# A change to a kernel

A Trainium2 kernel in raw Bass. Each change is traced through the code before it is run; then its result is given, and at the end why.

## The inputs

From the reference program:

~~~python
D_MODEL = 1024
BATCH = 1
SEQ = 512
DEPTH = 1
HEAD_DIM = 64
ATTN_SCALE = HEAD_DIM ** -0.5
SWA_Q_HEADS = 8
SWA_KV_HEADS = 2
SWA_GROUP = SWA_Q_HEADS // SWA_KV_HEADS
SWA_WINDOW = 128
SWA_BLOCK = 128
MOBA_HEADS = 8
MOBA_BLOCK = 256
MOBA_TOPK = 3
MOBA_Q_CHUNK = 32
NUM_BUCKETS = 32
MAX_EXACT = NUM_BUCKETS // 2
MAX_DISTANCE = 2048
N_ATTN_HEADS = SWA_Q_HEADS + MOBA_HEADS
SWA_Q_W = SWA_Q_HEADS * HEAD_DIM
SWA_KV_W = SWA_KV_HEADS * HEAD_DIM
MOBA_W = MOBA_HEADS * HEAD_DIM
N_BRANCHES = 2
IN_WIDTHS = (SWA_Q_W, SWA_KV_W, SWA_KV_W, MOBA_W, MOBA_W, MOBA_W, D_MODEL, D_MODEL)
IN_TOTAL = SWA_Q_W + 2 * SWA_KV_W + 3 * MOBA_W + N_BRANCHES * D_MODEL
D_FF = 4 * D_MODEL
N_MOD = 6
RMS_EPS = 1e-6
DEPTH_2 = 2
N_EVEN = (DEPTH_2 + 1) // 2
N_ODD = DEPTH_2 // 2
MIX_W = D_MODEL
A_WIDTH = MIX_W // 2
A_GROUPS = 8
A_GDIM = A_WIDTH // A_GROUPS
CHUNK = 128
B_WIDTH = MIX_W // 2
B_HEADS = 8
B_HDIM = B_WIDTH // B_HEADS
QBLOCK = 128
C_HEADS = 4
C_V = MIX_W // C_HEADS
def setup_inputs(seed=0):
    out = dict(first_inputs(seed))
    for name, value in second_inputs(seed + 1).items():
        if name != "x":
            out[name + "_2"] = value
    return out
def setup_inputs(seed=0):
    import zlib
    import numpy as np
    out = dict(_drawn_inputs(seed))
    spreads = {}
    factors = {'norm1_g': 7.591,
     'norm2_g': 2.879,
     'attn_sinks': 64.0,
     'sg_ln_g_2': 4.029,
     'sg_ln_b_2': 8.0,
     'sb_q_norm_g_2': 6.675,
     'sb_k_norm_g_2': 6.704,
     'od_conv_b_2': 8.0,
     'od_i_b_2': 64.0,
     'od_out_norm_g_2': 3.662}
    for name, (base, spread) in spreads.items():
        noise = np.random.default_rng([zlib.crc32(name.encode()), seed]).standard_normal(out[name].shape)
        drawn = base * np.exp(spread * noise) if base else spread * noise
        out[name] = jnp.asarray(drawn.astype(out[name].dtype))
    for name, factor in factors.items():
        out[name] = (out[name] * factor).astype(out[name].dtype)
    return out
~~~

## The kernel

This version passes the check below. Parts that the changes do not touch are left out, as marked.

~~~python
import itertools
from contextlib import ExitStack
import numpy as np
import concourse.bass as bass
from concourse import mybir
P = 128
S = 512
KT = 8
F32 = mybir.dt.float32
F32R = mybir.dt.float32r
ALU = mybir.AluOpType
ACT = mybir.ActivationFunctionType
AX = mybir.AxisListType.X
NEG = -1.0e30
EPS = 1e-6
NRAW = 4
NHL = 3
# ... lines 18 to 33 left out
FAST = (("m0", 0), ("m0", 1), ("m0", 2), ("m0", 3), ("m1", 0), ("m1", 1), ("m1", 2), ("m1", 3), ("m2", 0), ("m2", 1), ("m2", 2), ("m2", 3))
# ... lines 35 to 38 left out
PBANKS = {0: XB, 1: KB2, 2: XB, 4: YB, 3: XB, 6: YB, 5: XB}
FRESH = (0, 4)
XREAD, YREAD = {0: 0, 2: 1, 3: 2, 5: 3}, {4: 0, 6: 1}
QUARTER = {0: (0, 0), 1: (0, 0), 2: (0, 1), 4: (1, 1), 3: (1, 1), 6: (0, 1), 5: (1, 0)}
TURNED = (("m0", 3), ("m1", 3))
TURNS = ((0, 0), (1, 1), (0, 1), (1, 0))
# ... lines 45 to 48 left out
BEFORE_READ = {2: 6, 3: 4, 4: 3, 6: 2, 0: 0, 5: 5}
def chunk_plan():
# ... lines 51 to 62 left out
    def mlp(tag):
        out = []
        for b in range(4):
            ins = [(tag + "i", 8 * b + n) for n in range(8)]
            if (tag, b) not in FAST:
                out += ins + [(tag + "o", 8 * b + n) for n in range(8)]
                continue
            ins = [ins[n] for n in FF]
            q = [(tag + "b", 10 * b + m) for m in range(10)]
            early = [(tag + "b", 10 * b + m) for m in range(10, 14)] if (tag, b + 1) in FAST else []
            if (tag, b) == ("m0", 0):
                out += ins[:6] + q[:4] + ins[6:7] + q[4:6] + ins[7:] + q[6:] + early
            elif (tag, b - 1) in FAST:
# ... lines 76 to 88 left out
    plan += mlp("m2")
    return plan
TAGS = ("m0", "m1", "m2")
# ... lines 92 to 98 left out
def ring_plan():
    turn, free, fast = {}, {}, False
    at, used, last, tail = 0, [0] * NRAW, [None] * NRAW, 0
    for key in PLAN:
        q = quarter(key)
        if key in PARK or (q is not None and q < 6):
            if q == 5:
                free[key], last[NRAW - 1] = last[NRAW - 1], key
            continue
        if key[0][2:] == "i" and block_of(key) in FAST:
# ... lines 109 to 113 left out
        at = slot + 1
# ... lines 115 to 118 left out
def split_plan():
    out = []
    for key in PLAN:
        if key[0] == "ada" or quarter(key) is not None:
            continue
        out.append(key)
        tag, blk = key[0][:2], key[1] // 8
        if key[0][2:] == "i" and (tag, blk) in FAST and key[1] % 8 == FF[7]:
# ... lines 127 to 129 left out
SPLITS = split_plan()
NO = {key: n for n, key in enumerate(SPLITS)}
ADAS = [key for key in PLAN if key[0] == "ada"]
FB = {f: n for n, f in enumerate(FAST)}
FTAGS = [t for t in TAGS if (t, 2) in FAST]
# ... lines 135 to 158 left out
ADDED = {"m0": 0, "m1": 16, "m2": 24}
# ... lines 160 to 166 left out
def count_lo(tag, i):
    return count(tag, i) + 8 * sum(f < (tag, i // 8) for f in FAST)
def read_done(f, p, tt):
    if p in XREAD:
        return "xr", 8 * FB[f] + 2 * XREAD[p] + tt + 1
    return "yr", 4 * FB[f] + 2 * YREAD[p] + tt + 1
def kept_done(tag, tt):
    return "kr", 2 * FTAGS.index(tag) + tt + 1
def split_of(tag, blk, p, c):
    return NO[tag + "p", 14 * blk + 2 * p + c]
# ... lines 177 to 182 left out
def splits_at(tag, blk, c):
    if (tag, blk) == ("m0", 0):
        return c in (0, 2, 3, 6, 7)
    return c > 0 or (tag, blk - 1) in FAST
# ... lines 187 to 214 left out
def build(nc, W, X, CV, PAR, CON, OH, BAND, LNG, LNB, SGB, SGW, RB, OUT):
    scr = nc.dram_tensor("bias_scratch", (16, 640), F32)
    with ExitStack() as ctx:
        def sb(name, shape, dt=F32):
            return ctx.enter_context(nc.sbuf_tensor(name, shape, dt))
        sem = Sems(lambda name: ctx.enter_context(nc.semaphore(name)))
        A, B = [[sb(f"R{b}{p}", [P, KT, S], F32R) for p in "hl"] for b in range(2)]
        F, G = A, B
        WH = sb("WH", [P, NHL, 1024], F32R)
        WL = sb("WL", [P, NHL, 1024], F32R)
        RAW = sb("RAW", [P, NRAW, 1024])
        XT = sb("XT", [P, KT, S])
# ... lines 227 to 233 left out
        NS = sb("NS", [P, 8, 8])
# ... lines 235 to 240 left out
        def ps(b, lo=0, hi=S):
            return PSB[b][:, lo:hi]
# ... lines 243 to 248 left out
        def blocks(ap, n):
            return ap.rearrange("p (a b) -> p a b", a=n)
        def bcast(ap, n):
            return bass.AP(ap.tensor, ap.offset, [ap.ap[0], [0, n], ap.ap[1]])
        def part_of(tag, row, col, tt):
            if tag == "m2":
                at = 256 * row + 128 * tt
                return XT[:, 4 * col:4 * col + 4, at:at + 128]
            return blocks(Z[2 * row + col][:, 512 * tt:512 * tt + 512], 4)
        def spread_col(col, n):
            return bass.AP(col.tensor, col.offset, [col.ap[0], [0, n]])
# ... lines 260 to 274 left out
        nrs = NS[:, 7, 0:4]
# ... lines 276 to 292 left out
        ar.at = at0
        stay1, PTE = ar.take(1280), ar.take(2, 1280)
        ar.at = at0 + 3840
# ... lines 296 to 305 left out
        ar.at = at0
# ... lines 307 to 352 left out
        def slot(n):
            if n in ASIDE:
                return [t[:, 2 * (n - 3):2 * (n - 3) + 2, :].rearrange("p a b -> p (a b)") for t in B]
            return WH[:, n % NHL, :], WL[:, n % NHL, :]
        def slot_free(n):
            return 0 if n < 7 else {7: 2, 8: 3, 9: 1}.get(n, n - NHL + 1)
        def sync(e):
            for i in range(len(PLAN)):
                key = PLAN[i]
                if i == 2:
                    for k in range(0, KT, 2):
                        e.dma_start(XT[:, k:k + 2, :].rearrange("p k s -> p (k s)"),
                                    X[:, S * k:S * k + 2 * S]).then_inc(sem[f"d_x{k}"], 16)
                (tag, blk), q = block_of(key), quarter(key)
                if q is not None and q < 5 and (tag, blk - 1) in FAST:
                    e.wait_ge(sem["w_lo"], split_of(tag, blk - 1, (3, 4, 5)[q // 2], q % 2) + 1)
# ... lines 369 to 372 left out
                    e.wait_ge(sem["br_lo"], 8)
                elif q == 4 and tag == "m0":
                    e.wait_ge(sem["shift"], 4)
                elif q == 0:
                    e.wait_ge(sem["ol"], 8)
                before = BEFORE.get(key)
                if before is not None:
                    if before[0] == "ada":
                        e.wait_ge(sem["ada"], ADA_NO[before] + 1)
                    elif quarter(before) == 5:
                        e.wait_ge(sem["w_lo"], split_of(*block_of(before), 5, 1) + 1)
                    elif quarter(before) in (6, 7):
                        e.wait_ge(sem["tadd"], 8 * FB[block_of(before)] + 1 + quarter(before))
                    elif quarter(before) is not None:
                        e.wait_ge(sem["w_lo"], split_of(*block_of(before), 6, before[1] % 2) + 1)
                    else:
                        e.wait_ge(sem["w_lo"], NO[before] + 1)
                    if before in EARLY_KEYS:
                        e.wait_ge(sem["shift"], 1)
                if key == PARK[8]:
                    e.wait_ge(sem["ss"], 1)
                dst, there, _ = raw(key)
                e.dma_start(dst, W[i]).then_inc(sem[there], 16)
            for p in (1, 3, 6, 5):
# ... lines 397 to 407 stand in the diff
                for name, v in free.pop(b, ()):
                    e.wait_ge(sem[name], v)
            def three(b, wh, wl, hi, lo, first, last):
                e.matmul(ps(b), wh, hi, start=first, stop=False)
                e.matmul(ps(b), wh, lo, start=False, stop=False)
                return e.matmul(ps(b), wl, hi, start=False, stop=last)
            def gemm(jobs, x, ready=None, mid=None, mid_at=5, ks=range(KT)):
                for at, k in enumerate(ks):
                    if at == mid_at and mid is not None:
                        mid()
                    for key, b, after in jobs:
                        n = NO[key]
                        s = n % NHL
                        if at == 0:
                            e.wait_ge(sem["w_lo"], n + 1)
                            open_bank(b)
                        if ready is not None:
                            e.wait_ge(sem[ready(k)[0]], ready(k)[1])
                        w = slice(128 * k, 128 * k + 128)
                        t = three(b, WH[:, s, w], WL[:, s, w], x[0][:, k, :], x[1][:, k, :], at == 0, at == KT - 1)
                        if at == KT - 1:
                            t.then_inc(sem["mm"])
                for key, b, after in jobs:
                    free[b] = (after,)
            def vgemm_part(tag, c0, c, x, banks, after):
# ... lines 433 to 435 left out
                for tt, b in enumerate(banks):
                    if c == 0:
                        open_bank(b)
                    for kk in range(2):
                        k = 2 * c + kk
                        last = k == KT - 1
                        h1, l1 = x[0][:, k, 128 * tt:128 * tt + 128], x[1][:, k, 128 * tt:128 * tt + 128]
                        wh, wl = wh_all[:, 512 * kk:512 * kk + 512], wl_all[:, 512 * kk:512 * kk + 512]
                        e.matmul(ps(b), h1, wh, start=(k == 0), stop=False)
                        e.matmul(ps(b), h1, wl, start=False, stop=False)
                        t = e.matmul(ps(b), l1, wh, start=False, stop=last)
                        if tt == 3 and kk == 1:
                            t.then_inc(sem["mm"])
# ... lines 449 to 461 left out
            def sums(i):
                e.wait_ge(sem["ssq"], SSQ[i + 1])
                open_bank(6)
                token_sums(SQ, 0).then_inc(sem["ss"])
                free[6] = (("rs", RS[i] + 1),)
            def sums_wide(i):
                e.wait_ge(sem["ssq"], SSQ[i + 1])
                open_bank(7)
                e.matmul(ps(7), cc("ones"), SQ[:], start=True, stop=True).then_inc(sem["ss"])
                free[7] = (("sqrt", NORM[i] + 1),)
            def bring(i):
                e.wait_ge(sem["rs"], RS[i] + 2)
                open_bank(7)
                spread(NS[:, i, 0:4], 7, "spr")
                free[7] = (("rb", BRING[i]),)
            def condition():
                e.wait_ge(sem["cs"], 1)
                e.wait_ge(sem["d_c"], 16)
                for half in range(2):
                    e.matmul(ps(half), orow, crow[:, 512 * half:512 * half + 512], start=True,
                             stop=True).then_inc(sem["cs"])
            def keep_busy(times):
                for _ in range(times):
# ... lines 485 to 503 stand in the diff
                    for n in ns:
                        wh, wl = slot(n)
                        if k == 0:
                            e.wait_ge(sem["w_lo"], n + 1)
                        w = slice(128 * k, 128 * k + 128)
                        t = three(n, wh[:, w], wl[:, w], A[0][:, k, :], A[1][:, k, :], k == 0, k == KT - 1)
                        if k == KT - 1:
                            t.then_inc(sem["mm"])
                            free[n] = (("qkv", n + 1),)
                for ns in ((0, 1), (2,), (3,), (4,), (5,)):
                    part(ns, 0)
                    part(ns, 1)
                for k in range(2, 7):
                    part(range(6), k)
                part((0, 1, 2), 7)
                part((3, 4, 5), 7)
                vgemm_part("vb", 0, 0, A, VBANKS, ("tok", 0))
                e.wait_ge(sem["d_oh"], 48)
                for n, (lo, hi) in enumerate(((0, 512), (512, 640))):
                    open_bank(2 + n)
                    e.matmul(PSB[2 + n][0:16, 0:hi - lo], rbt[0:32, :], oh[0:32, lo:hi],
                             start=True, stop=True).then_inc(sem["vb_ps"])
                    free[2 + n] = (("vb_sb", n + 1),)
# ... lines 527 to 571 left out
            def turn_swa(j):
                for m, (e_, half) in enumerate((e_, half) for e_ in range(2) for half in range(2)):
                    b, E = 2 + m, ERS[2 * (j % 2) + e_]
                    open_bank(b)
                    for i in (2 * half, 2 * half + 1):
                        for jj in range(1 if i == 0 else 2):
                            c0 = SPT[i] - (0 if half == 0 else SPT[2]) + 128 * jj
# ... lines 579 to 644 left out
            def merge():
                for n in range(8):
# ... lines 647 to 649 left out
                    for half in range(2):
                        b = WIDE[(2 * n + half) % 4]
                        open_bank(b)
                        for k in range(4 * half, 4 * half + 4):
# ... lines 654 to 656 left out
                            t = three(b, WH[:, s, w], WL[:, s, w], B[0][:, k, :], B[1][:, k, :], k % 4 == 0, k % 4 == 3)
                        t.then_inc(sem["mm" if half else "br_a"])
                        free[b] = (("mrg", 3 * n + 1 + half),)
# ... lines 660 to 680 left out
                t.then_inc(sem["shift"])
                free[1] = (("shift", 4),)
            def early_chunk(j, mid=None):
                gemm([(EARLY_KEYS[j], EARLY_BANKS[j], ("scaled", j + 1))], B, lambda k: ("flo", FOLD["wo"] + k + 1), mid, 6)
            def token_norm(tag, norm):
                e.wait_ge(sem["ssq"], SSQ[norm + 1])
                open_bank(6)
                token_sums(SQ, 0).then_inc(sem["tss"])
                free[6] = (("tms", 2 * STAGS.index(tag) + 1),)
            def product(tag, blk, p):
                lows = count_lo(tag, 8 * blk) - 1
                name, banks = PRODUCTS[p][0], PBANKS[p]
                pair_done = {"A11": 1, "A12": 2, "S2": 4, "S3": 3, "S1": 3, "A22": 2, "S4": 4}[name]
                kept = p == 1
                opens = (tag, blk - 1) not in FAST if kept else p in FRESH
                ends = (tag, blk + 1) not in FAST if kept else True
                chain = not kept
                for c in range(2):
                    n = split_of(tag, blk, p, c)
                    s = n % NHL
                    e.wait_ge(sem["w_lo"], n + 1)
                    e.wait_ge(sem["mlp_lo"], lows + 4 * (2 * c + 1) + pair_done)
                    for tt, b in enumerate(banks):
                        if c == 0 and tt and (tag, blk) in TURNED and p in TURN_IN:
# ... lines 705 to 718 stand in the diff
                            t.then_inc(sem["pt"])
                for tt, b in enumerate(banks):
                    if not kept:
                        free[b] = (read_done((tag, blk), p, tt),)
                    elif ends:
                        free[b] = (kept_done(tag, tt),)
            def turn_quarter(tag, n):
                row, col = TURNS[n]
                for tt in range(2):
                    name, value = (kept_done(tag, tt), read_done((tag, 3), 3, tt), read_done((tag, 3), 6, tt),
                                   read_done((tag, 3), 5, tt))[n]
                    e.wait_ge(sem[name], value)
                for half, b in enumerate(TURN_BANKS[n]):
                    open_bank(b)
                    for f in range(2):
                        for tt in range(2):
                            y = part_of(tag, row, col, tt)[:, 2 * half + f, :]
                            t = e.transpose(ps(b, 256 * f + 128 * tt, 256 * f + 128 * tt + 128), y, ident)
                    t.then_inc(sem["ytr"])
                    free[b] = (("yx", ADDED[tag] + PER_BANK[tag] * (2 * SUMMED[n] + half + 1)),)
            def turn_x(ks):
                for k in ks:
                    b = (2, 3, 6, 7)[k % 4]
                    open_bank(b)
                    for tt in range(4):
                        t = e.transpose(ps(b, 128 * tt, 128 * tt + 128), XT[:, k, 128 * tt:128 * tt + 128], ident)
                    t.then_inc(sem["ytr"])
                    free[b] = (("yx", ADDED["m2"] + k + 1),)
            def fast_block(tag, blk, x, ready, norm):
                def job(c):
                    return (tag + "i", 8 * blk + FF[c]), in_bank(tag, blk, c), ("mlp_rr", count(tag, 8 * blk + c))
                for c in range(8):
# ... lines 751 to 762 left out
                    if (tag, blk) == ("m2", 0) and 2 <= c < 6:
                        turn_x(range(2 * c - 4, 2 * c - 2))
                for p in ORDER:
                    product(tag, blk, p)
# ... lines 767 to 776 left out
            def bring_both():
                e.wait_ge(sem["rs"], RS[2] + 8)
                open_bank(7)
                spread(NS[:, 6, 0:4], 7, "spr")
                free[7] = (("rb", BRING[2]),)
                open_bank(6)
                spread(NS[:, 5, 0:4], 6, "spr")
# ... lines 784 to 950 left out
            def gate_columns():
                e.wait_ge(sem["wgs"], 1)
                open_bank(2)
                for k in range(KT):
                    g, c0 = k % 4, COLS["wg"][0] + 32 * k
                    t = e.matmul(PSB[2][32 * g:32 * g + 32, :], par[:, c0:c0 + 32], XT[:, k, :],
# ... lines 957 to 965 left out
            def odd_out():
                def part(j, ks):
                    n, b = NO["owo", j], owo_bank(j)
                    s = n % NHL
                    for k in ks:
# ... lines 971 to 975 left out
                        t = three(b, WH[:, s, w], WL[:, s, w], G[0][:, k, :], G[1][:, k, :], k == 0, k == KT - 1)
                        if k == KT - 1:
                            t.then_inc(sem["mm"])
# ... lines 979 to 1034 left out
            mlp("m2", F, lambda k: ("flo", FOLD["owo"] + k + 1), 5)
        def scalar(e):
            his = iter(range(len(SPLITS)))
            def hi(times=1):
                for n in itertools.islice(his, times):
                    src, there, value = raw(SPLITS[n])
                    e.wait_ge(sem[there], value)
                    if slot_free(n):
                        e.wait_ge(sem["mm"], slot_free(n))
# ... lines 1044 to 1047 left out
            def head_sqrt(c):
# ... lines 1049 to 1052 left out
                e.activation(blocks(wide_norm(c), 8), bass.AP(k.tensor, k.offset, [k.ap[0], k.ap[1], [0, 64]]),
# ... lines 1054 to 1063 left out
            def square(i, k, x_done):
                e.wait_ge(sem[x_done[0]], x_done[1])
                if k == 0:
                    e.activation(SQ[:], XT[:, 0, :], ACT.Square).then_inc(sem["sq"])
# ... lines 1068 to 1070 left out
                e.activation(TMP[:, k % 4, :], XT[:, k, :], ACT.Square).then_inc(sem["sq"])
            def fold(k, g, x_done, dst=F):
                e.wait_ge(sem[x_done[0]], x_done[1])
                e.activation(dst[0][:, k, :], XT[:, k, :], ACT.Identity, scale=g).then_inc(sem["fhi"])
# ... lines 1075 to 1078 left out
            def start():
# ... lines 1080 to 1087 left out
                for k in range(KT):
                    e.wait_ge(sem[f"d_x{k - k % 2}"], 16)
                    e.activation(xs[:, k, :], XT[:, k, :], ACT.Square).then_inc(sem["sq"])
# ... lines 1091 to 1104 left out
            def keep(key, dst, b, done):
                e.wait_ge(sem["mm"], NO[key] + 1)
                e.activation(dst, ps(b), ACT.Copy).then_inc(sem[done])
            def first_projections():
# ... lines 1109 to 1121 left out
                for tt in range(4):
                    if tt < 3:
                        e.wait_ge(sem["vmm"], tt + 1)
                    else:
                        e.wait_ge(sem["mm"], NO["vb", 3] + 1)
# ... lines 1127 to 1146 left out
            def pt_copies(j):
# ... lines 1148 to 1151 left out
                else:
# ... lines 1153 to 1155 left out
                    pt_copy(j, 4, PT[:, :, 1024:1280], blocks(ps(7), 2))
# ... lines 1157 to 1159 left out
            def gate_b(n, weights=False):
                keep_b = n % 2 if n < 2 else WIDE[n % 4]
                e.wait_ge(sem["mm"], NO["gb", n] + 1)
# ... lines 1163 to 1166 left out
                e.activation(XT[:, n, :], XT[:, n, :], ACT.Sigmoid).then_inc(sem["ga_s"])
            def side(n):
                name, j = SIDE[n]
                dst = {"qb": QB, "kb": KB, "ga": XT}[name][:, j, :]
# ... lines 1171 to 1214 left out
            def fast_block(tag, blk, norm):
                at, lows = FB[tag, blk], count_lo(tag, 8 * blk) - 1
                for c in range(8):
                    k, x, i = c // 2, TMP[:, c % 2, :], 8 * blk + c
                    if (tag, blk) == ("m2", 0) and 3 <= c < 7:
# ... lines 1220 to 1222 left out
                    if (tag, blk) == ("m0", 0) and c < EARLY:
                        e.wait_ge(sem["scaled"], c + 1)
                        e.wait_ge(sem["shift"], 4)
                        e.activation(x, x, ACT.Relu, bias=NS[:, 1, c:c + 1]).then_inc(sem["mlp_rr"])
                        if c == 0:
                            e.wait_ge(sem["mm"], NO[EARLY_KEYS[-1]] + 1)
                    else:
                        e.wait_ge(sem["mm"], NO[tag + "i", 8 * blk + FF[c]] + 1)
# ... lines 1231 to 1246 left out
                first = (tag, blk - 1) not in FAST and tag != "m2"
# ... lines 1248 to 1271 left out
            def late_fold(tag, at):
                k = LATE[at]
                e.wait_ge(sem["yx"], ADDED[tag] + (9 + at if tag == "m0" else 5 + at // 2))
                e.activation(F[0][:, k, :], XT[:, k, :], ACT.Identity,
                             scale=gs[:, k:k + 1] if tag == "m0" else pc("mix1", k)).then_inc(sem["fhi"])
            def final_square(at):
                k = LATE[at]
                if at == 0:
                    e.wait_ge(sem["w_lo"], split_of("m0", 3, 5, 0) + 1)
# ... lines 1281 to 1284 left out
                e.activation(TMP[:, at % 4, :] if at else SQ2, XT[:, k, :], ACT.Square,
                             scale=pc("final", k)).then_inc(sem["sqf"])
            def late_square(tag, at):
# ... lines 1288 to 1290 left out
                e.activation(dst, XT[:, LATE[at], :], ACT.Square).then_inc(sem["sq"])
            def x_rows(ks):
                for k in ks:
                    e.wait_ge(sem["ytr"], 8 * FTAGS.index("m2") + k + 1)
                    e.wait_ge(sem["flo"], FOLD["owo"] + k + 1)
                    e.activation(XT[:, k, :], ps((2, 3, 6, 7)[k % 4]), ACT.Copy).then_inc(sem["yx"])
            def first_read(tag, blk, p):
                row, col = QUARTER[p]
                for tt in range(2):
                    if tt:
                        e.wait_ge(sem["mm"], split_of(tag, blk, p, 1) + 1)
                    else:
                        e.wait_ge(sem["pt"], 7 * FB[tag, blk] + ORDER.index(p) + 1)
                    z = part_of(tag, row, col, tt)
                    y = blocks(ps(PBANKS[p][tt]), 4)
                    done = sem[read_done((tag, blk), p, tt)[0]]
                    if tag == "m0":
                        e.activation(z, y, ACT.Copy).then_inc(done)
                    else:
                        m = 2 * row + tt
                        e.wait_ge(sem["tms"], 2 * STAGS.index(tag) + 2)
                        e.activation(z, y, ACT.Copy, scale=NS[:, 3, m:m + 1]).then_inc(done)
# ... lines 1313 to 1336 left out
            def st_copies(m):
# ... lines 1338 to 1344 left out
                copy(4, PTE[:, :, 1024:1280], blocks(ps(7), 2))
# ... lines 1346 to 1353 left out
            def even():
                sqrt(NS[:, 5, 0:4], RS[2] + 1)
                sqrt(NS[:, 6, 0:4], RS[2] + 6)
# ... lines 1357 to 1362 left out
                for tt in range(4):
                    if tt < 3:
                        e.wait_ge(sem["vmm"], 3 + tt + 1)
                    else:
                        e.wait_ge(sem["mm"], NO["evg", 3] + 1)
                    e.activation(VG[:, tt, :], ps(GBANKS[tt]), ACT.Gelu_apprx_tanh,
                                 scale=NS[:, 6, tt:tt + 1]).then_inc(sem["tok"])
# ... lines 1370 to 1375 left out
                for tt in range(4):
                    if tt < 3:
                        e.wait_ge(sem["vmm"], 6 + tt + 1)
                    else:
                        e.wait_ge(sem["mm"], NO["ev", 3] + 1)
                    e.activation(VE[:, tt, :], ps(EBANKS[tt]), ACT.Identity,
                                 scale=NS[:, 6, tt:tt + 1]).then_inc(sem["tok"])
# ... lines 1383 to 1424 left out
            def v_odd(half):
                for tt in range(4):
                    if tt < 3:
                        e.wait_ge(sem["vmm"], 9 + 3 * half + tt + 1)
                    else:
                        e.wait_ge(sem["mm"], NO["ov", 4 * half + 3] + 1)
                    at = 4 * tt + 2 * half
                    e.activation(VO[:, at:at + 2, 1:257], blocks(ps((0, 1, 4, 5)[tt]), 2), ACT.Identity,
                                 scale=NS[:, 4, tt:tt + 1]).then_inc(sem["tok"])
# ... lines 1434 to 1445 left out
            def ml_squares(h):
                c = cs8[:, h % 2, :]
                for n, (tt, b, c0, v0, w) in enumerate(TILES):
                    skip = 0 if v0 else 1
                    v = v0 - 1 + skip
                    col = 20 if v0 else 16 + tt
# ... lines 1452 to 1454 left out
                    e.activation(HTR[h % 2][:, tt, v:v + w - skip], ps(b, c0 + skip, c0 + w), ACT.Square,
                                 accum_out=c[:, col:col + 1]).then_inc(sem["msq"])
# ... lines 1457 to 1468 left out
            def odd():
# ... lines 1470 to 1472 left out
                sqrt(NS[:, 4, 0:4], RS[4] + 1)
# ... lines 1474 to 1532 left out
            mlp("m2", 5)
        def vector(e):
            los, adas = iter(range(len(SPLITS))), iter(ADAS)
            def lo(times=1):
                for n in itertools.islice(los, times):
                    src, (wh, wl) = raw(SPLITS[n])[0], slot(n)
                    e.wait_ge(sem["w_hi"], n + 1)
                    e.tensor_tensor(wl, src, r32(wh), ALU.subtract).then_inc(sem["w_lo"])
            def ada():
                key = next(adas)
                j, (src, there, value) = key[1], raw(key)
                c0 = COLS["ada_b"][0] + j
                e.wait_ge(sem[there], value)
                e.tensor_tensor_reduce(src, src, CSB[:], 1.0, par[:, c0:c0 + 1], ALU.mult, ALU.add,
# ... lines 1547 to 1551 left out
            def mean_eps(i, n):
                e.wait_ge(sem["ss"], NORM[i] + 1)
                e.tensor_scalar(n, PSB[6][:, 0:4], 1.0 / 1024, EPS, ALU.mult, ALU.add).then_inc(sem["rs"])
# ... lines 1555 to 1557 left out
            def sums(i):
                mean_eps(i, NS[:, i, 0:4])
                rsqrt(i, NS[:, i, 0:4])
            def ssq(i, k):
                if k:
                    e.wait_ge(sem["sq"], 8 * i + k + 1)
                    e.wait_ge(sem["ssq"], SSQ[i] + k - 1)
                    e.tensor_tensor(SQ[:], SQ[:], TMP[:, k % 4, :], ALU.add).then_inc(sem["ssq"])
# ... lines 1566 to 1568 left out
            def fold(k, g, tag, dst=F):
                e.wait_ge(sem["fhi"], FOLD[tag] + k + 1)
                e.scalar_tensor_tensor(dst[1][:, k, :], XT[:, k, :], g, r32(dst[0][:, k, :]), ALU.mult,
                                       ALU.subtract).then_inc(sem["flo"])
            def add_x(k, b, done):
                e.tensor_tensor(XT[:, k, :], ps(b), XT[:, k, :], ALU.add).then_inc(sem[done])
            def add_gated(k, b, gate, done):
                e.scalar_tensor_tensor(XT[:, k, :], ps(b), gate, XT[:, k, :], ALU.mult, ALU.add).then_inc(sem[done])
            def start():
                def scaled(k):
                    e.wait_ge(sem["g1"], k + 1)
                    e.scalar_tensor_tensor(TMP[:, k % 4, :], XT[:, k, :], gs[:, 8 + k:9 + k], ps(7), ALU.mult,
                                           ALU.mult).then_inc(sem["nrm0"])
                def shifted_rest(k):
                    e.wait_ge(sem["h1_hi"], k + 1)
                    e.scalar_tensor_tensor(A[1][:, k, :], TMP[:, k % 4, :], mod_col(k), r32(A[0][:, k, :]), ALU.add,
# ... lines 1585 to 1588 left out
                for k in range(1, KT):
# ... lines 1590 to 1592 left out
                    e.tensor_tensor(xs[:, 0, :], xs[:, 0, :], xs[:, k, :], ALU.add).then_inc(sem["ssq"])
# ... lines 1594 to 1614 left out
            def first_projections():
                lo(2)
                e.wait_ge(sem["d_oh"], 48)
                for n, (c0, c1) in enumerate(((0, 512), (512, 640))):
                    e.wait_ge(sem["vb_ps"], n + 1)
                    e.tensor_tensor(vbias[0:16, c0:c1], PSB[2 + n][0:16, 0:c1 - c0], ohm[0:16, c0:c1],
                                    ALU.add).then_inc(sem["vb_sb"])
                lo(3)
            def softmax(j):
# ... lines 1624 to 1631 left out
                for m, (e_, i) in enumerate(tiles(j)):
# ... lines 1633 to 1639 left out
                    e.tensor_tensor_reduce(ERS[z][:, off:off + w], ps(b, c0, c0 + w), rev(e_, w), -0.125, init,
                                           ALU.add, ALU.min, sm[:, z, i:i + 1]).then_inc(sem["smx"])
            def swa_sinks(j):
                for e_, h in enumerate(heads(j)[1]):
                    z = 2 * (j % 2) + e_
                    e.wait_ge(sem["smx"], 8 * j + 8)
                    e.tensor_scalar(sm[:, z, 16:20], sm[:, z, 0:4], pc("sinks", h), None, ALU.add).then_inc(sem["dn"])
# ... lines 1647 to 1651 left out
            def swa_n(j):
# ... lines 1653 to 1655 left out
                e.tensor_tensor(m[:, :, 16:20], m[:, :, 16:20], m[:, :, 8:12], ALU.add).then_inc(sem["dn"])
# ... lines 1657 to 1689 left out
            def merge():
                for n in range(8):
# ... lines 1692 to 1696 left out
                    e.tensor_tensor(TMP[:, j, :], ps(b), XT[:, n, :], ALU.mult).then_inc(sem["mrg"])
                    e.wait_ge(sem["mm"], NO["br", n] + 1)
# ... lines 1699 to 1701 left out
                    e.tensor_tensor(TMP[:, j, :], TMP[:, j, :], TMP[:, j2, :], ALU.add).then_inc(sem["mrg"])
# ... lines 1703 to 1705 left out
                e.scalar_tensor_tensor(gs[:, 16:24], mod[:, 32:40], 1.0, par[:, n2:n2 + 8], ALU.add,
                                       ALU.mult).then_inc(sem["g2"])
                e.wait_ge(sem["g2"], 1)
                for k in range(8):
                    e.wait_ge(sem["mm"], NO["wo", k] + 1)
# ... lines 1711 to 1715 left out
            def gate_weights():
                c0, (m0, m1) = COLS["wg"][0], COLS["mix1"]
                w, g = blocks(par[:, c0:c0 + 256], 8), par[:, m0:m1]
                e.tensor_tensor(w, w, bass.AP(g.tensor, g.offset, [g.ap[0], g.ap[1], [0, 32]]),
                                ALU.mult).then_inc(sem["wgs"])
            def norm2():
# ... lines 1722 to 1724 left out
                def scaled(k):
                    if k > 3:
                        e.wait_ge(sem["h2_lo"], k - 3)
                    e.scalar_tensor_tensor(TMP[:, k % 4, :], XT[:, k, :], gs[:, 16 + k:17 + k], SQ[:], ALU.mult,
                                           ALU.mult).then_inc(sem["nrm1"])
                def shifted_rest(k):
                    e.wait_ge(sem["h2_hi"], k + 1)
                    e.scalar_tensor_tensor(F[1][:, k, :], TMP[:, k % 4, :], mod_col(24 + k), r32(F[0][:, k, :]),
                                           ALU.add, ALU.subtract).then_inc(sem["h2_lo"])
# ... lines 1734 to 1741 left out
                e.tensor_scalar(NS[:, 1, 0:EARLY], PSB[1][:, 0:EARLY], 1.0 / 32, None, ALU.mult).then_inc(sem["shift"])
                cf, cm = COLS["final"][0], COLS["mix0"][0]
                e.tensor_tensor(gs[:, 0:8], par[:, cf:cf + 8], par[:, cm:cm + 8], ALU.mult)
            def t_add(tag, blk, name, c):
# ... lines 1746 to 1749 left out
                    e.wait_ge(sem[f"park{2 + c}"], 32 + 16 * (at + 1))
                    e.tensor_tensor(b12, b12, b11, ALU.subtract).then_inc(sem["tadd"])
                elif name == "T2":
                    e.wait_ge(sem[f"park{4 + c}"], 32 + 16 * (at + 1))
                    e.wait_ge(sem["tadd"], 8 * at + 1 + c)
                    e.tensor_tensor(TX[c], TX[c], b12, ALU.subtract).then_inc(sem["tadd"])
                elif name == "T3":
                    e.wait_ge(sem["tadd"], 8 * at + 3 + c)
                    e.wait_ge(sem["w_lo"], split_of(tag, blk, 0, c) + 1)
                    e.tensor_tensor(b11, TX[c], b11, ALU.subtract).then_inc(sem["tadd"])
                else:
                    e.wait_ge(sem["tadd"], 8 * at + 5 + c)
                    e.wait_ge(sem["w_lo"], split_of(tag, blk, 2, c) + 1)
                    b21 = raw((tag + "b", 10 * blk + 6 + c))[0]
                    e.tensor_tensor(TX[c], b21, TX[c], ALU.subtract).then_inc(sem["tadd"])
            def y_add(tag, row, col, tt, b, done):
                z, y = part_of(tag, row, col, tt), blocks(ps(b), 4)
                if tag == "m0":
                    e.tensor_tensor(z, y, z, ALU.add).then_inc(done)
                else:
                    m = 2 * row + tt
                    e.wait_ge(sem["tms"], 2 * STAGS.index(tag) + 2)
                    e.scalar_tensor_tensor(z, y, NS[:, 3, m:m + 1], z, ALU.mult, ALU.add).then_inc(done)
# ... lines 1773 to 1778 stand in the diff
                        e.wait_ge(sem["pt"], 7 * FB[tag, blk] + ORDER.index(p) + 1)
                    before = (tag, blk if p in (3, 6) else blk - 1)
                    if before in FAST:
                        name, value = read_done(before, BEFORE_READ[p], tt)
                        e.wait_ge(sem[name], value)
# ... lines 1784 to 1789 stand in the diff
                        e.wait_ge(sem["mm"], split_of(tag, blk, 1, 1) + 1)
                    else:
                        e.wait_ge(sem["pt"], 7 * FB[tag, blk] + 2)
                    e.wait_ge(sem["xr"], read_done((tag, blk), 0, tt)[1])
                    y_add(tag, 0, 0, tt, KB2[tt], sem["kr"])
            def fast_block(tag, blk, norm):
                at, lows = FB[tag, blk], count_lo(tag, 8 * blk) - 1
                adds = (tag, blk - 1) in FAST or tag == "m2"
                x0, x1, x2, x3 = [TMP[:, n, :] for n in range(4)]
                a11, a21, a12, a22 = x0[:, 0:256], x0[:, 256:512], x1[:, 0:256], x1[:, 256:512]
                def h_lo(name, k, m, src):
                    e.wait_ge(sem["mlp_hi"], lows + 4 * k + m)
                    e.tensor_tensor(combo(name, False, k), src, r32(combo(name, True, k)),
                                    ALU.subtract).then_inc(sem["mlp_lo"])
                for c in range(8):
                    i, k, did = 8 * blk + c, c // 2, 16 * at + 4 * (c // 2)
                    if (tag, blk) == ("m0", 0) and c < EARLY:
                        e.wait_ge(sem["h2_lo"], KT)
                        e.wait_ge(sem["mm"], NO[EARLY_KEYS[c]] + 1)
                        e.tensor_tensor(TMP[:, c % 2, :], ps(EARLY_BANKS[c]), SQ[:], ALU.mult).then_inc(sem["scaled"])
                    if splits_at(tag, blk, c):
                        lo()
                    e.wait_ge(sem["mlp_sq"], count(tag, i))
# ... lines 1813 to 1824 left out
                    else:
                        e.tensor_tensor(x2[:, 256:512], a21, a22, ALU.add).then_inc(sem["hs"])
# ... lines 1827 to 1840 left out
                for s in range(1, 14):
                    if turned and s in (10, 12):
# ... lines 1843 to 1847 left out
                        continue
# ... lines 1849 to 1856 left out
                    elif s == 4 and (tag, blk + 1) not in FAST:
# ... lines 1858 to 1860 left out
                if turned:
# ... lines 1862 to 1869 left out
                    for at in range(1, 8):
                        e.wait_ge(sem["sq"], 8 * i + at + 1)
                        e.wait_ge(sem["ssq"], SSQ[i] + at - 1)
                        e.tensor_tensor(SQ[:], SQ[:], TMP[:, at % 4, :], ALU.add).then_inc(sem["ssq"])
                    if tag == "m0":
                        lo(2)
                        for at in range(1, 8):
# ... lines 1877 to 1879 left out
                            e.tensor_tensor(SQ2, SQ2, TMP[:, at % 4, :], ALU.add).then_inc(sem["ssqf"])
# ... lines 1881 to 1883 left out
            def quarter_sum(tag, n):
                row, col = TURNS[n]
                for half, b in enumerate(TURN_BANKS[n]):
                    f = 4 * col + 2 * half
                    e.wait_ge(sem["ytr"], 8 * FTAGS.index(tag) + 2 * n + half + 1)
                    if tag == "m0":
                        for d in range(2):
                            x = XT[:, f + d, 256 * row:256 * row + 256]
                            e.scalar_tensor_tensor(x, ps(b, 256 * d, 256 * d + 256), mod_col(40 + f + d), x, ALU.mult,
                                                   ALU.add).then_inc(sem["yx"])
                        continue
                    x = XT[:, f:f + 2, 256 * row:256 * row + 256]
                    e.tensor_tensor(x, blocks(ps(b), 2), x, ALU.add).then_inc(sem["yx"])
            def late_rest(tag, at):
                k = LATE[at]
                e.wait_ge(sem["fhi"], FOLD[tag] + at + 1)
                e.scalar_tensor_tensor(F[1][:, k, :], XT[:, k, :], gs[:, k:k + 1] if tag == "m0" else pc("mix1", k),
                                       r32(F[0][:, k, :]), ALU.mult, ALU.subtract).then_inc(sem["flo"])
            def token_mean(tag, norm):
                n = NS[:, 3, 0:4]
                e.wait_ge(sem["tss"], STAGS.index(tag) + 1)
                e.tensor_scalar(n, PSB[6][:, 0:4], 1.0 / 1024, EPS, ALU.mult, ALU.add).then_inc(sem["tms"])
# ... lines 1906 to 1910 left out
            def sums_both():
                na, nb, done = NS[:, 5, 0:4], NS[:, 6, 0:4], sem["rs"]
                e.wait_ge(sem["ss"], 4)
                e.tensor_scalar(na, PSB[6][:, 0:4], 1.0 / 1024, EPS, ALU.mult, ALU.add).then_inc(done)
# ... lines 1915 to 1922 left out
                e.tensor_scalar(nb, nb, EPS, None, ALU.add).then_inc(done)
# ... lines 1924 to 1927 left out
            def even_rr(m, b):
                e.wait_ge(sem["mm"], NO[TODO[m]] + 1)
                e.tensor_tensor(QKE[m], ps(b), SQ[:], ALU.mult).then_inc(sem["eqk"])
            def head_norm(c):
                for m in (2 * c, 2 * c + 1):
                    mul, add = (1.0, 64 * EPS) if m % 2 == 0 else (1.0 / 64, EPS)
                    e.wait_ge(sem["hss"], 2 * c + 2)
                    e.tensor_scalar(HN[:, 8 * m:8 * m + 8], PSB[2 if c else 7][:, 8 * m:8 * m + 8], mul, add, ALU.mult,
                                    ALU.add).then_inc(sem["hn"])
# ... lines 1937 to 1944 left out
            def scale_x(k):
                e.scalar_tensor_tensor(XT[:, k, :], XT[:, k, :], pc("final", k), ps(6), ALU.mult,
                                       ALU.mult).then_inc(sem["fx"])
            def st_scan(h):
# ... lines 1949 to 1951 left out
                for i in STICK:
# ... lines 1953 to 1955 left out
                    e.tensor_tensor_scan(left, left, back(band[:, 512 - w:511]), 0.0, ALU.mult,
                                         ALU.add).then_inc(sem["scn"])
# ... lines 1958 to 1971 left out
            def eu(n):
                j = 2 + n % 2
                e.wait_ge(sem["mm"], NO["eu", n] + 1)
# ... lines 1975 to 1983 left out
            def even():
# ... lines 1985 to 2000 left out
                for tt in range(4):
# ... lines 2002 to 2006 left out
                    e.tensor_scalar(st[:, tt, 8:9], st[:, tt, 7:8], EPS, None, ALU.add).then_inc(sem["ln"])
                lo()
                head_apply(0)
                for tt in range(4):
# ... lines 2011 to 2018 left out
                    e.tensor_tensor(v, v, LB, ALU.add).then_inc(done)
# ... lines 2020 to 2023 left out
                for gp in range(4):
                    e.wait_ge(sem["spg"], gp + 1)
                    e.tensor_tensor(blocks(MX[:, gp, :], 4), blocks(ps(WIDE[(2 + gp) % 4]), 4), bcast(SBT[:, gp, :], 4),
                                    ALU.add).then_inc(sem["mx"])
# ... lines 2028 to 2070 left out
                for k in range(8):
                    e.wait_ge(sem["mm"], NO["ewo", k] + 1)
# ... lines 2073 to 2076 left out
            def conv_in(o, b):
                e.wait_ge(sem["mm"], NO["oqk", OQK[o]] + 1)
# ... lines 2079 to 2083 left out
            def taps(o):
                n, t = OQK[o], TMP[:, o % 4, :]
                e.wait_ge(sem["cv0"], o + 1)
                for d in range(3):
                    if d:
                        e.wait_ge(sem["cv"], 3 * o + d)
                    e.scalar_tensor_tensor(t, CT[:, o % 2, d:d + S], pc("convw", 4 * n + d), t, ALU.mult,
                                           ALU.add).then_inc(sem["cv"])
            def qk_rest(o):
                rest(G, o, QK[:, OQK[o], :], ("qk_hi", o + 1), "qk_lo")
            def gates():
                cib, cfb, done = COLS["ib"][0], COLS["fb"][0], sem["gt"]
                e.tensor_scalar(LI, LI, par[:, cib:cib + 1], None, ALU.add).then_inc(done)
                e.tensor_scalar(FX, FX, par[:, cfb:cfb + 1], None, ALU.add).then_inc(done)
# ... lines 2098 to 2103 left out
                e.tensor_tensor(T2, T2, FX, ALU.add).then_inc(done)
# ... lines 2105 to 2116 left out
            def ml_mask(h):
                e.wait_ge(sem["nm"], h + 1)
                e.tensor_tensor(blocks(TMP[:, 2 + h % 2, :], 4), blocks(NMB[:, h, :], 4), bcast(cc("cmask"), 4),
                                ALU.add).then_inc(sem["dm"])
# ... lines 2121 to 2129 left out
            def ml_den(h):
# ... lines 2131 to 2147 left out
                e.tensor_tensor(c[:, 16:17], c[:, 16:17], c[:, 20:21], ALU.add).then_inc(done)
# ... lines 2149 to 2153 left out
                e.tensor_scalar(c[:, 16:20], c[:, 16:20], 1.0 / 256, EPS, ALU.mult, ALU.add).then_inc(done)
# ... lines 2155 to 2176 left out
            def og(n):
                e.wait_ge(sem["mm"], NO["oo", n] + 1)
                e.tensor_tensor(OG[:, n % 2, :], ps(n % 2), SQ[:], ALU.mult).then_inc(sem["og_rr"])
            def odd():
# ... lines 2181 to 2226 left out
                for k in range(8):
                    e.wait_ge(sem["mm"], NO["owo", k] + 1)
# ... lines 2229 to 2244 left out
            mlp("m2", 5)
        def gpsimd(e):
# ... lines 2247 to 2263 left out
            for n in range(8):
                e.wait_ge(sem["mrg"], 3 * n + 1)
                e.dma_start(XT[:, n, :], X[:, S * n:S * n + S]).then_inc(sem[f"d_r{n % 4}"], 16)
# ... lines 2267 to 2312 left out
def kernel(**inputs):
# ... lines 2314 to 2337 left out
    for i, (k, n) in enumerate(plan):
# ... lines 2339 to 2345 left out
        elif k in quarters:
            blk, half, col, c = n // 10, int(n % 10 > 3), int(n % 10 in (2, 3, 4, 5, 8, 9)), n % 2
            r0 = 1024 * blk + 512 * half + 256 * c
            W[i] = quarters[k][r0:r0 + 256, 512 * col:512 * col + 512].reshape(2, 128, 512).transpose(
# ... lines 2350 to 2393 left out
~~~

## The check

Each version is built for the chip and then run in the instruction-level simulator with its race detector on. The run must end, and the outputs must be finite and agree with the reference within bounds. A version can fail by a data race, a semaphore race, a deadlock, NaN or inf, wrong values, a read of memory that it has not written, or a refusal by the build. The simulator fills memory that was never written with NaN and refuses most reads of bytes that still belong to an earlier tile.

## Change 1, to the kernel above

~~~diff
--- before.py
+++ after.py
@@ -397,11 +397,18 @@
                 row, col = QUARTER[p]
                 for tt in range(2):
                     name, value = kept_done("m2", tt) if p == 1 else read_done(("m2", 3), p, tt)
+                    at = 256 * row + 128 * tt
+                    if (p, tt) == (5, 1):
+                        for half in range(2):
+                            e.wait_ge(sem[name], value + half)
+                            f0 = 4 * col + 2 * half
+                            e.dma_start(blocks(OUT, 8)[:, f0:f0 + 2, at:at + 128],
+                                        XT[:, f0:f0 + 2, at:at + 128]).then_inc(sem["d_out"], 16)
+                        continue
                     e.wait_ge(sem[name], value)
-                    at = 256 * row + 128 * tt
                     e.dma_start(blocks(OUT, 8)[:, 4 * col:4 * col + 4, at:at + 128],
                                 part_of("m2", row, col, tt)).then_inc(sem["d_out"], 16)
-            e.wait_ge(sem["d_out"], 16 * 8)
+            e.wait_ge(sem["d_out"], 16 * 9)
         free = {}
         def tensor(e):
             def open_bank(b):
@@ -485,19 +492,19 @@
                     e.matmul(PSB[5][:, 0:128], ident, ident, start=True, stop=True)
             def norm_start():
                 e.wait_ge(sem["d_con"], 16)
-                for at in range(1, 7):
+                for at, times in ((2, 2), (3, 2), (4, 2), (5, 2), (6, 1)):
                     e.wait_ge(sem["ssq"], at)
-                    keep_busy(3)
+                    keep_busy(times)
                 e.wait_ge(sem["ssq"], 7)
                 token_sums(xs[:, 0, :], 0).then_inc(sem["ss"])
                 e.wait_ge(sem["rs"], RS[0] + 2)
                 spread(nrs, 7, "spr")
                 free[7] = (("nrm0", 8),)
-                keep_busy(8)
+                keep_busy(6)
                 e.wait_ge(sem["nrm0"], 1)
-                keep_busy(3)
+                keep_busy(2)
                 e.wait_ge(sem["h1_hi"], 1)
-                keep_busy(2)
+                keep_busy(1)
             def first_projections():
                 def part(ns, k):
                     e.wait_ge(sem["h1_lo"], k + 1)
@@ -705,14 +712,19 @@
                             turn_quarter(tag, TURN_IN[p])
                         if c == 0 and (opens or not kept):
                             open_bank(b)
-                        for kk in range(2):
+                        halved = (tag, blk, p, c, tt) == ("m2", 3, 5, 1, 1)
+                        for half, kk in itertools.product(range(2 if halved else 1), range(2)):
                             k = 2 * c + kk
                             at_t = slice(128 * tt, 128 * tt + 128)
+                            f0, f1 = (256 * half, 256 * half + 256) if halved else (0, 512)
                             h1, l1 = combo(name, True, k)[:, at_t], combo(name, False, k)[:, at_t]
-                            wh, wl = WH[:, s, 512 * kk:512 * kk + 512], WL[:, s, 512 * kk:512 * kk + 512]
-                            e.matmul(ps(b), h1, wh, start=opens and k == 0, stop=False, skip_group_check=chain)
-                            e.matmul(ps(b), h1, wl, start=False, stop=False, skip_group_check=chain)
-                            t = e.matmul(ps(b), l1, wh, start=False, stop=ends and k == 3, skip_group_check=chain)
+                            wh, wl = [w[:, s, 512 * kk + f0:512 * kk + f1] for w in (WH, WL)]
+                            y = ps(b, f0, f1)
+                            e.matmul(y, h1, wh, start=opens and k == 0, stop=False, skip_group_check=chain)
+                            e.matmul(y, h1, wl, start=False, stop=False, skip_group_check=chain)
+                            t = e.matmul(y, l1, wh, start=False, stop=ends and k == 3, skip_group_check=chain)
+                            if halved and (half, kk) == (0, 1):
+                                t.then_inc(sem["pt"])
                         if tt == 1:
                             t.then_inc(sem["mm"])
                         elif c == 1:
@@ -1773,6 +1785,9 @@
             def y_read(tag, blk, p):
                 row, col = QUARTER[p]
                 for tt in range(2):
+                    if (tag, blk, p, tt) == ("m2", 3, 5, 1):
+                        last_read(PBANKS[p][1])
+                        continue
                     if tt:
                         e.wait_ge(sem["mm"], split_of(tag, blk, p, 1) + 1)
                     else:
@@ -1784,6 +1799,19 @@
                     else:
                         e.wait_ge(sem["yx"], ADDED["m2"] + 8)
                     y_add(tag, row, col, tt, PBANKS[p][tt], sem[read_done((tag, blk), p, tt)[0]])
+            def last_read(b):
+                row, col = QUARTER[5]
+                m = 2 * row + 1
+                name, value = read_done(("m2", 2), BEFORE_READ[5], 1)
+                e.wait_ge(sem[name], value)
+                for half in range(2):
+                    if half:
+                        e.wait_ge(sem["mm"], split_of("m2", 3, 5, 1) + 1)
+                    else:
+                        e.wait_ge(sem["pt"], 7 * len(FAST) + 1)
+                    z, y = part_of("m2", row, col, 1)[:, 2 * half:2 * half + 2, :], ps(b, 256 * half, 256 * half + 256)
+                    e.scalar_tensor_tensor(z, blocks(y, 2), NS[:, 3, m:m + 1], z, ALU.mult,
+                                           ALU.add).then_inc(sem["xr"])
             def kept_read(tag, blk):
                 for tt in range(2):
                     if tt:
~~~

### Trace

1. The hunks, in order.
- `sync`: for `(p, tt) == (5, 1)` one output DMA becomes two, over `XT[:, f0:f0+2, 384:512]`. Waits use `value + half`, and the end wait on `d_out` goes from 16*8 to 16*9.
- `norm_start`: fewer dummy matmuls into bank 5, and the wait `ssq >= 1` is dropped.
- `product`: for `("m2", 3, 5, 1, 1)` the matmuls run twice, on columns 0:256 then 256:512 of bank `PBANKS[5][1]`. There is one extra `pt` increment after the first half.
- `y_read`: the same case goes to `last_read`.
- `last_read`: two `scalar_tensor_tensor` instructions on half banks, each incrementing `xr`.

2. Output DMAs. `QUARTER[5]` is (1, 0), so row = 1, col = 0, at = 256 + 128 = 384. Half 0 takes f0 = 0 and half 1 takes f0 = 2, so blocks 0:2 and 2:4 of `XT` and of `blocks(OUT, 8)`. The old DMA covered blocks 0:4 at the same columns, so the union is unchanged. The loop issued 4 * 2 = 8 DMAs; now 7 + 2 = 9, which equals 16*9. Each DMA adds 16 and the only wait printed in this path is on the full total. Closed by `e.wait_ge(sem["d_out"], 16 * 9)`.

3. Values of `xr`. `FB[("m2", 3)]` is 11 and `XREAD[5]` is 3. `read_done(("m2", 3), 5, 0)` gives 8*11 + 6 + 0 + 1 = 95, and tt = 1 gives 96. The new code increments twice after 95, to 96 and 97. Sync waits for 96 before the first DMA and 97 before the second. Both increments come from Vector instructions, whose queue is strict FIFO. Could a later product shift by the extra count? Product 5 is last in the order suggested by `PBANKS`, and this is the last fast block in `FAST`, so no printed later wait on `xr` is affected. Closed.

4. `norm_start`. The old loop waited for `ssq` at 1 through 6; the new one starts at 2. The wait at 7 before `token_sums(xs[:, 0, :], 0)` remains, and it implies all smaller values. The removed dummies write only bank 5 from `ident`, and `d_con` is still waited for. The results are not named as read. The `rs`, `nrm0` and `h1_hi` waits stay. Closed: only timing changes.

5. Matmul slices. With `halved`, `itertools.product(range(2), range(2))` yields (0,0), (0,1), (1,0), (1,1) as (half, kk). For c = 1, k is 2, 3, 2, 3. Weight slices are 0:256, 512:768, then 256:512, 768:1024 of slot `s`. The output is `ps(b, 0, 256)` and then `ps(b, 256, 512)`, so every column still receives k = 2 and k = 3 with three terms each. In other calls `half` is only 0 and the range is 0:512, as before. `itertools` is imported at the top.

6. Flags. For p = 5, `opens` is `p in FRESH`, which is false, so `start` stays false in both halves and no `first_mm` clears the bank's bits. The second half therefore cannot erase the first half's accumulation. `stop` is set on k = 3 in each half; the Trainium skill states that `last_mm` has no observable effect. `skip_group_check=chain` is true because p is not 1. Values close.

7. Counts on `pt` and `mm`. `pt` rises once per product at tt = 0, c = 1, giving 7 per fast block. With 12 blocks it reaches 84 at tt = 0 of the last product: 7*11 + 6 + 1 = 84. The new increment after (half, kk) = (0, 1) makes 85, which equals `7 * len(FAST) + 1`. After the loops `t` is the final matmul of half 1, and `if tt == 1: t.then_inc(sem["mm"])` still gives one `mm` for the split. `last_read` waits for `split_of("m2", 3, 5, 1) + 1` in half 1. There is no cycle: the tensor side waits for nothing between the halves.

8. Operands in `last_read`. `z` is `part_of("m2", 1, 0, 1)[:, 2*half:2*half+2, :]`, shape [128, 2, 128]; `y` is 256 columns viewed as two blocks of 128. Shapes agree. There is one PSUM tensor input, one SBUF tensor input and a [P, 1] scalar, which is legal. `m` = 3, matching 2*row + tt. `y_add` also waited for `tms`; the new function omits it. Is `NS[:, 3, 3:4]` ordered? The tt = 0 pass on the same Vector stream calls `y_add`, which waits for `tms` first, and the increment seen there covers the four columns. The previous add to `z` is covered by `read_done(("m2", 2), 5, 1)` = 80 + 6 + 2 = 88. Both close.

9. The bank during the overlap. Half 0 of `last_read` waits only for `pt >= 85`, carried by the matmul that ends columns 0:256. Right after it the tensor engine issues six matmuls, for half 1, to columns 256:512 of the same bank b and all four quadrants, since 128 tokens are written. Meanwhile Vector reads `ps(b, 0, 256)` of that same bank. Does anything order these two? The wait on `mm` comes only at `if half:`, after the first read was issued, and the tensor side has no wait on `xr` between halves. Nothing orders them in either direction.

10. Is byte disjointness enough? The Trainium skill's PSUM page says a TensorE write and a VectorE access on one bank and quadrant at once raise `PSUM_COLLISION`, also for disjoint columns, and that guarding goes by bank × quadrant, not by address. Before this change, tt = 1 waited for `mm` past the last write, and the tt = 0 `pt` released a bank that tt = 1 does not write, as `banks` holds two banks. `head_norm` shows the same care: it waits for `hss` at `2 * c + 2` before reading either 8-column piece of one bank.

11. Is the overlap real in time? The six 256-column matmuls of half 1 are already queued behind the increment, and Vector starts on that increment. It had finished or was finishing the tt = 0 read, which may delay the start. The accesses can overlap and no edge prevents it, so an ordering-based detector flags them on any schedule.

12. Ranking. The counts, slices, flags, DMAs and omitted waits close. The one fault is the unordered Vector read of columns 0:256 against the tensor writes of columns 256:512 in bank `PBANKS[5][1]`. It gives no wrong byte by address, so the forecast depends on bank conflicts being checked, which the check's race category includes. The expected first failure is a PSUM bank conflict at the very last product.

Verdict before the run: it fails with a data race (chance of passing: 30 in 100).

### Result

The version failed with a data race.

~~~text
PsumBankConflict: PSUM bank conflict (core 0): DVE READ(ps3) and the earlier PE WRITE(ps3) both use PSUM bank 3, partitions 0-31, and nothing orders them: the earlier instruction is PE instruction #7814 and engine DVE is only synchronized with PE instructions through #7808.
Prior Instruction I-17126 :  PE Matmult out=[dt.float32@ps3_set+256:[[512, 128], [1, 256]]] in=[dt.float32r@WH_set+1792:[[3072, 128], [1, 256]], dt.float32r@R1l_set+1920:[[4096, 128], [1, 128]]] start_tensor_calc=False stop_tensor_calc=True tile_size=(128, 128) tile_position=(0, 0)  update:S[mm]++1
Current Instruction I-7790 : DVE TensorScalarPtr wait:S[pt]>=85 out=[dt.float32@XT_set+384:[[4096, 128], [512, 2], [1, 128]]] in=[dt.float32@ps3_set:[[512, 128], [1, 256]], dt.float32@NS_set+27:[[64, 128], [1, 1]], dt.float32@XT_set+384:[[4096, 128], [512, 2], [1, 128]]] op0=AluOpType.mult reverse0=False op1=AluOpType.add reverse1=False apply_transpose=False is_tensor_scalar_addr=False is_scalar_tensor_tensor=True is_tensor_tensor_scan=False negate_second_output=False  update:S[xr]++1
~~~

## Trying a fix

Step 9 found it: the `pt>=85` read of ps3 columns 0:256 syncs DVE through PE #7808, while #7814, the `mm` matmul at ps3+256, ends six later writes. Both halves need that `mm`; the premature `pt` signal then has no waiter and goes.

~~~diff
--- before.py
+++ after.py
@@ -724,6 +724,4 @@
                             e.matmul(y, h1, wl, start=False, stop=False, skip_group_check=chain)
                             t = e.matmul(y, l1, wh, start=False, stop=ends and k == 3, skip_group_check=chain)
-                            if halved and (half, kk) == (0, 1):
-                                t.then_inc(sem["pt"])
                         if tt == 1:
                             t.then_inc(sem["mm"])
@@ -1805,9 +1803,6 @@
                 name, value = read_done(("m2", 2), BEFORE_READ[5], 1)
                 e.wait_ge(sem[name], value)
+                e.wait_ge(sem["mm"], split_of("m2", 3, 5, 1) + 1)
                 for half in range(2):
-                    if half:
-                        e.wait_ge(sem["mm"], split_of("m2", 3, 5, 1) + 1)
-                    else:
-                        e.wait_ge(sem["pt"], 7 * len(FAST) + 1)
                     z, y = part_of("m2", row, col, 1)[:, 2 * half:2 * half + 2, :], ps(b, 256 * half, 256 * half + 256)
                     e.scalar_tensor_tensor(z, blocks(y, 2), NS[:, 3, m:m + 1], z, ALU.mult,
~~~

The `mm` wait now stands before both half reads, so every write to bank 3 is finished first. `pt` ends at 84, which the tt = 0 read still waits for. The two reads still raise `xr` to 96 and 97, and the two output DMAs stay split, with `d_out` at 16*9. The tensor side waits for neither read, so no cycle arises. The remaining risk is a fault at the new DMAs, which the stopped run may have hidden. Chance of passing: 94 in 100.

The patched version passed the check.

The run confirms that one `mm` wait before both reads removes the conflict on bank 3; the patched version was not run on a chip. The patch cures the fault and adds no more order than the shared bank needs. It gives up reading half 0 while half 1 is multiplied, so the halved matmul loop now serves no purpose; the split reads and output DMAs stay. The forecast's 84 for tt = 0 rests on the left-out `ORDER`.

## Why change 1 failed

The deciding rule comes from the message and the PSUM skill page: accesses by two engines that nothing orders conflict by bank and partition quadrant, whichever columns they touch. Before the change, `y_read` waited for `mm` at tt = 1, past the bank's last write. A chip can be harmed too: overlapping TensorE writes and VectorE reads raise `PSUM_COLLISION` (status 1004), and colliding reads mostly return wrong data. Not run on a chip.

The trace in hindsight. The trace's forecast was right. Step 9 decided it, with the bank rule in step 10. Some closings rest on left-out lines: `ORDER` in steps 3 and 7, the rest of `token_mean` in step 8, the contents of `XB` in step 10. Step 11's timing guess, "It had finished or was finishing the tt = 0 read", is tested by no run. The patched version keeps the `norm_start` edit, the halved slices and flags, the two half reads and the nine output DMAs, and it passed the check. Of step 7, the single `mm` increment remains, while the extra `pt` increment is gone.

To carry over. When a last matmul group is split by columns so that another engine can read the first part early, check that every later matmul that writes the same PSUM bank and quadrants is ordered with that read, either before it or after it; disjoint columns do not separate them.
